# A change to a kernel

A Trainium2 kernel in raw Bass. Each change is traced through the code before it is run; then its result is given, and at the end why.

## The inputs

From the reference program:

~~~python
D_MODEL = 1024
BATCH = 1
SEQ = 512
DEPTH = 1
CHUNK = 64
Q_BLOCK = 128
HEAD_DIM = 64
N_RET_HEADS = 8
N_FOX_HEADS = 8
RET_WIDTH = N_RET_HEADS * HEAD_DIM
FOX_WIDTH = N_FOX_HEADS * HEAD_DIM
MIX_WIDTH = RET_WIDTH + FOX_WIDTH
N_MEM = 256
N_XATTN_HEADS = 4
XATTN_HEAD_DIM = D_MODEL // N_XATTN_HEADS
D_FF = -(-8 * D_MODEL // (3 * 256)) * 256
ROPE_BASE = 10000.0
EPS = 1e-6
NEG_INF = -1e30
IN_SIZES = (RET_WIDTH, RET_WIDTH, RET_WIDTH, RET_WIDTH, FOX_WIDTH, FOX_WIDTH, FOX_WIDTH, N_FOX_HEADS)
IN_WIDTH = sum(IN_SIZES)
MIX_WIDTH_2 = D_MODEL
ATT_WIDTH = MIX_WIDTH_2 // 2
POOL_WIDTH = MIX_WIDTH_2 - ATT_WIDTH
N_Q_HEADS = ATT_WIDTH // HEAD_DIM
N_KV_HEADS = 2
Q_PER_KV = N_Q_HEADS // N_KV_HEADS
KV_WIDTH = N_KV_HEADS * HEAD_DIM
GRID_W = 64
AXIS_ROPE_DIM = HEAD_DIM // 2
ROPE_THETA = 10000.0
POOL_WINDOWS = (2, 4, 8, 16)
N_POOL_GROUPS = len(POOL_WINDOWS)
POOL_GROUP_DIM = POOL_WIDTH // N_POOL_GROUPS
D_FF_2 = 2816
CONV_W = 3
N_MOD = 6
def setup_inputs(seed=0):
    out = dict(first_inputs(seed))
    for name, value in second_inputs(seed + 1).items():
        if name != "x":
            out[name + "_2"] = value
    return out
def setup_inputs(seed=0):
    import zlib
    import numpy as np
    out = dict(_drawn_inputs(seed))
    spreads = {}
    factors = {'g_mix': 2.838,
     'g_ret_out': 6.593,
     'g_fox_q': 8.0,
     'g_fox_k': 8.0,
     'g_xattn': 8.0,
     'g_mem': 8.0,
     'g_xq': 8.0,
     'g_xk': 8.0,
     'g_ffn': 4.169,
     'b_ada_2': 6.301,
     'norm1_g_2': 8.0,
     'q_norm_g_2': 29.671,
     'k_norm_g_2': 27.635,
     'pool_scale_2': 4.209,
     'norm2_g_2': 23.591,
     'conv_b_2': 51.153}
    for name, (base, spread) in spreads.items():
        noise = np.random.default_rng([zlib.crc32(name.encode()), seed]).standard_normal(out[name].shape)
        drawn = base * np.exp(spread * noise) if base else spread * noise
        out[name] = __import__('jax').numpy.asarray(drawn.astype(out[name].dtype))
    for name, factor in factors.items():
        out[name] = (out[name] * factor).astype(out[name].dtype)
    return out
~~~

## The kernel

This version passes the check below. Parts that the changes do not touch are left out, as marked.

~~~python
from contextlib import ExitStack
import numpy as np
import concourse.bass as bass
from concourse import mybir
F32 = mybir.dt.float32
F32R = mybir.dt.float32r
ALU = mybir.AluOpType
ACT = mybir.ActivationFunctionType
AX = mybir.AxisListType
P = 128
T = 512
D = 1024
KT = D // P
TT = T // P
COLS = 256
HEAD = 64
# ... lines 17 to 30 left out
PAD = 8
PADDED = T + 2 * PAD
STREAM = [("mix_fm", 10), ("mix_tm", 4), ("memk", 4), ("memv", 4), ("out", 4), ("xq", 4), ("xo", 4),
          ("ffn", FT), ("down", 12), ("in2", 6), ("out2", 4), ("ffn2", FT), ("down2", 12)]
PAIRS = [("mix_fm", 10), ("mix_tm", 4), ("memk", 4), ("memv", 4), ("out", 4), ("xq", 4), ("xo", 4),
# ... lines 36 to 44 left out
SLAB0 = firsts(STREAM)
PAIR0 = firsts(PAIRS)
# ... lines 47 to 51 left out
C_EPS, C_EPS64, C_ONE, C_MEAN_D, C_MEAN_X, C_HALF = range(6)
def build(nc, w_slabs, x_t, mem_t, par_d, con_d, wff_d, rope1_d, rope2_d, decay_d, sel_d, rcnt_d, ada_d, out_t):
    with ExitStack() as ctx:
        at = [-(-nc.sbuf_base // 64) * 64]
        def sb(name, shape, dt=F32, offset=None):
            size = 4 * int(np.prod(shape[1:]))
            if offset is None:
                offset = at[0]
                at[0] += -(-size // 64) * 64
            return nc.alloc_sbuf_tensor_at(name, shape, dt, offset=offset)
# ... lines 62 to 66 left out
        xh = sb("xh", [P, KT, T], F32R)
        xl_at = at[0]
        xl = sb("xl", [P, KT, T], F32R)
        ret_raw = sb("ret_raw", [P, 4, T], offset=xl_at)
        raw = [sb(f"raw{i}", [P, KT, COLS]) for i in range(2)]
        whi = [sb(f"whi{i}", [P, KT, COLS], F32R) for i in range(2)]
        wlo = [sb(f"wlo{i}", [P, KT, COLS], F32R) for i in range(2)]
# ... lines 74 to 78 left out
        warm = sb("warm", [P, 1])
# ... lines 80 to 84 left out
        tail = at[0]
        def rg_sb(name, shape, kib, dt=F32):
            return sb(name, shape, dt, offset=region + int(kib * 1024))
# ... lines 88 to 119 left out
        fl = rg_sb("fl", [P, FT, T], 44, F32R)
        adar = [sb(f"adar{i}", [P, KT, P], offset=tail + 4096 * i) for i in range(2)]
        adacc = [sb(f"adacc{i}", [P, P], offset=tail + 8192 + 512 * i) for i in range(2)]
        assert tail + 8192 + 1024 <= nc.sbuf_usable_end, (tail + 9216, nc.sbuf_usable_end)
        q2 = rg_sb("q2", [P, 4, T], 0)
        k2 = rg_sb("k2", [P, T], 8)
        v2 = rg_sb("v2", [P, TT, P], 10)
# ... lines 127 to 135 stand in the diff
        k2l = rg_sb("k2l", [P, T], 14, F32R)
        v_fm = rg_sb("v_fm", [P, T], 58)
# ... lines 138 to 143 stand in the diff
        def ccol(i, n=1):
            return con[:, CONSTS["cols"] + i:CONSTS["cols"] + i + n]
        def ring(step, name):
            c = 8 * (step % 4) + 2 * ("max", "bias", "sum", "inverse").index(name)
            return small[:, c:c + 2]
        q_scale, eps_rows, mem_scale, token_root = small[:, 32:64], small[:, 48:52], small[:, 52:54], small[:, 56:60]
        def pcol(name, i=0):
            return par[:, PARAMS[name] + i:PARAMS[name] + i + 1]
        def f(a):
            return a.bitcast(F32)
# ... lines 154 to 157 left out
        wlo_ready = sem("wlo_ready")
        slab_done = sem("slab_done")
        pair_free = sem("pair_free")
# ... lines 161 to 171 left out
        tables_in = sem("tables_in")
# ... lines 173 to 181 left out
        ATT = "scores negmax exp norm tp pt pv hi lo"
        fox = sems("fox", ATT)
        xat = sems("xat", ATT)
        gqa = sems("gqa", ATT)
        xkn = sems("xkn", "sq stat var sd out vsd vscale")
        xqn = sems("xqn", "sq stat var sd")
        qkn = sems("qkn", "sq cp stat sd k out hi lo")
# ... lines 189 to 194 left out
        def _(sp):
# ... lines 196 to 207 left out
            sp.dma_start(wff[:, :, :], wff_d).then_inc(wff_in, 16)
            for u in range(1, 4):
                load_x(u)
            for s in range(2):
                sp.dma_start(raw[s][:, :, :], w_slabs[s]).then_inc(raw_in[s], 16)
            sp.dma_start(rope1[:, :, :], rope1_d).then_inc(mix_tables_in, 16)
            sp.dma_start(sel[:, :], sel_d).then_inc(mix_tables_in, 16)
            for i in range(2):
                sp.dma_start(decay[i][:, :, :], decay_d[i]).then_inc(decay_in[i], 16)
            load_pairs(1, SLAB0["memk"] // 2 + 1)
            for c in range(2, RET_HEADS // 2):
                sp.wait_ge(ret["mul"], 2 * TT * (c - 1))
                sp.dma_start(decay[c % 2][:, :, :], decay_d[c]).then_inc(decay_in[c % 2], 16)
            sp.wait_ge(ret["pv"], RET_HEADS // 2)
            sp.dma_start(memx[:, :, :], mem_t.rearrange("(k p) m -> p k m", p=P)).then_inc(mem_in, 16)
            load_pairs(SLAB0["memk"] // 2 + 1, SLAB0["ffn"] // 2 + 2)
            def load_ada(j, s):
                sp.dma_start(adar[s][:, :, :], ada_d[j]).then_inc(ada_in[s], 16)
            for j in range(2):
                load_ada(j, j)
            with sp.Fori(0, FT // 2) as i:
                for q in range(4):
                    s = q % 2
                    sp.wait_ge(ada["acc"], i * 4 + (q + 1))
                    sp.dma_start(adar[s][:, :, :], ada_d[bass.ds(i * 4 + (q + 2), 1)].rearrange(
                        "o p k n -> (o p) k n")).then_inc(ada_in[s], 16)
                for s in range(2):
                    g = SLAB0["ffn"] + 4 + s
                    sp.wait_ge(wlo_ready, i * 2 + (g - 1))
                    sp.dma_start(raw[s][:, :, :], w_slabs[bass.ds(i * 2 + g, 1)].rearrange(
                        "o p k n -> (o p) k n")).then_inc(raw_in[s], 16)
            first = SLAB0["ffn"] // 2 + 2 + FT // 2
            load_pairs(first, first + 1)
            for j in range(2 * FT + 2, MODS):
                sp.wait_ge(ada["acc"], j - 1)
                load_ada(j, j % 2)
# ... lines 244 to 250 stand in the diff
                sp.wait_ge(pair_free, PAIR0["down2"] + m + 3)
                sp.dma_start(out_v[:, 2 * m:2 * m + 2, :], h[:, 2 * m:2 * m + 2, :]).then_inc(out_done, 16)
            sp.wait_ge(out_done, 4 * 16)
        @block.gpsimd
        def _(pool_e):
            with pool_e.Fori(0, SLABS // 2) as i:
                for s in range(2):
                    pool_e.wait_ge(whi_ready, i * 2 + (s + 1))
                    nc.gpsimd.tensor_tensor(wlo[s][:, :, :], raw[s][:, :, :], f(whi[s][:, :, :]),
                                            ALU.subtract).then_inc(wlo_ready, 1)
        @block.scalar
        def _(act):
            seq = [0]
            def link(ins):
                seq[0] += 1
                ins.then_inc(act_step, 1)
                act.wait_ge(act_step, seq[0])
            def make_hi(g):
                if g >= SLABS:
                    return
                act.wait_ge(raw_in[g % 2], 16 * (g // 2 + 1))
                if g >= 2:
                    act.wait_ge(slab_done, g - 1)
                nc.scalar.activation(whi[g % 2][:, :, :], raw[g % 2][:, :, :], ACT.Copy).then_inc(whi_ready, 1)
            def finish_norm(n, hi, shift, beside):
                act.wait_ge(n["sum"], 1)
                nc.scalar.activation(token_root, att[0][:, 0:TT], ACT.Sqrt, bias=ccol(C_EPS)).then_inc(n["sd"], 1)
# ... lines 278 to 315 left out
            for u in range(4):
                act.wait_ge(slab_done, u + 1)
                for j in range(2):
# ... lines 319 to 322 left out
                    for r in range(4):
                        last = nc.scalar.activation(tmp[t % 2][32 * r:32 * r + 32, :],
# ... lines 325 to 328 left out
            for u in range(4, 8):
# ... lines 330 to 333 left out
                for j in range(2):
                    t = 2 * (u - 4) + j
                    b = lin[2 * (u % 2) + j]
                    dst = (qf if t < 4 else kf)[:, t % 4, :]
                    nc.scalar.activation(squares[t // 4][:, t % 4, :], b[:, :], ACT.Square).then_inc(foxn["sq"], 1)
                    last = nc.scalar.activation(dst, b[:, :], ACT.Copy)
# ... lines 340 to 358 left out
            for u in range(10, 14):
                act.wait_ge(slab_done, u + 1)
                v = vr if u < 12 else vf
                for j in range(2):
                    c0 = (u % 2) * COLS
                    for a in range(2):
                        t = 2 * j + a
                        last = nc.scalar.activation(v[:, t, c0:c0 + COLS], lin[2 * (u % 2) + j][:, a * COLS:(a + 1) * COLS],
# ... lines 367 to 383 left out
            def softmax_act(a, steps, group, tbank, width, blocks, scaled, out, hi_out, extra=None):
                for j in range(steps + 2):
# ... lines 386 to 395 left out
                    if j < steps:
                        act.wait_ge(a["negmax"], j + 1)
                        for e in range(2):
                            n, w = 2 * j + e, width(j)
                            nc.scalar.activation(expd[n % 4][:, 0:w], att[n % 4][:, 0:w], ACT.Exp,
                                                 bias=ring(j, "bias" if scaled else "max")[:, e:e + 1],
                                                 scale=q_scale[:, n:n + 1] if scaled else 1.0,
                                                 accum_out=ring(j, "sum")[:, e:e + 1]).then_inc(a["exp"], 1)
# ... lines 404 to 407 left out
            def fox_hi(c):
                nc.scalar.activation(xh[:, 4 + c, :], lin[2 + c % 2][:, :], ACT.Copy).then_inc(fox["hi"], 1)
            def beside_fox_act(j):
# ... lines 411 to 416 left out
                if 9 <= j < 13:
                    for k in range(2 * (j - 9), 2 * (j - 9) + 2):
                        nc.scalar.activation(memh[:, k, :], memx[:, k, :], ACT.Copy, scale=pcol("g_mem", k)
# ... lines 420 to 426 left out
                    gn_square(u)
                if 0 <= u - 2 < 4:
                    gn_hi(u - 2)
            act.wait_ge(norms["mem"]["sum"], 1)
            nc.scalar.activation(mem_scale, att[1][:, M:M + 2], ACT.Sqrt, bias=ccol(C_EPS)).then_inc(xkn["vsd"], 1)
            for u in range(4):
# ... lines 433 to 445 stand in the diff
            for u in range(4):
# ... lines 447 to 457 stand in the diff
                act.wait_ge(xkn["var"], hd + 1)
                nc.scalar.activation(tmp[hd][:, 0:M], tmp[hd][:, 0:M], ACT.Sqrt).then_inc(xkn["sd"], 1)
            def residual_act(name, n, slabs_per_pair=1, split=None):
                def ahead(u, s):
                    make_hi(SLAB0[name] + u * slabs_per_pair + s + 2)
                if n is not None and split is None:
                    nc.scalar.activation(warm[:, :], ccol(C_ONE), ACT.Sqrt)
                for u in range(4):
                    for s in range(slabs_per_pair - (u == 3)):
                        ahead(u, s)
                    for j in range(2):
# ... lines 469 to 474 stand in the diff
                            act.wait_ge(pair_free, PAIR0[name] + u + 3)
                        if split is not None:
                            hi, gain = split
                            nc.scalar.activation(hi[:, k, :], h[:, k, :], ACT.Copy, scale=pcol(gain, k)).then_inc(n["hi"], 1)
# ... lines 479 to 485 stand in the diff
                g = SLAB0["xq"] + u
                p = PAIR0["xq"] + u
                act.wait_ge(slab_done, g + 1)
                for j in range(2):
                    t = 2 * u + j
                    b = lin[2 * (p % 2) + j]
                    nc.scalar.activation(squares[t // 4][:, t % 4, :], b[:, :], ACT.Square).then_inc(xqn["sq"], 1)
                    last = nc.scalar.activation(qx[:, t, :], b[:, :], ACT.Copy, scale=pcol("g_xq", j))
                last.then_inc(pair_free, 1)
                make_hi(g + 2)
            act.wait_ge(xqn["var"], 1)
            nc.scalar.activation(q_scale[:, 0:16], q_scale[:, 0:16], ACT.Sqrt, scale=float(M)).then_inc(xqn["sd"], 1)
            def xat_hi(hd):
                for j in range(2):
                    nc.scalar.activation(xah[:, 2 * hd + j, :], lin[2 + j][:, :], ACT.Copy).then_inc(xat["hi"], 1)
            softmax_act(xat, 8, 2, lin[0:2], lambda j: M, lambda j: 2, True,
                        lambda n: probt[0][:, 2 * (n // 4 % 2):2 * (n // 4 % 2) + 2, P * (n % 4):P * (n % 4 + 1)], xat_hi)
            residual_act("xo", norms["ffn"], split=(xh, "g_ffn"))
            act.wait_ge(norms["ffn"]["sum"], 1)
            nc.scalar.activation(rstd[:, :], att[0][:, :], ACT.Sqrt, bias=ccol(C_EPS)).then_inc(norms["ffn"]["sd"], 1)
            with act.Fori(0, FT // 2) as i:
                for s in range(2):
                    g = SLAB0["ffn"] + s
                    act.wait_ge(ffn["g"], i * 2 + (s + 1))
                    nc.scalar.activation(tmp[s][:, :], tmp[s][:, :], ACT.Silu).then_inc(ffn["act"], 1)
                    act.wait_ge(raw_in[s], i * 16 + 16 * (g // 2 + 2))
                    nc.scalar.activation(whi[s][:, :, :], raw[s][:, :, :], ACT.Copy).then_inc(whi_ready, 1)
                    act.wait_ge(ffn["y"], i * 2 + (s + 1))
                    nc.scalar.activation(fh[:, bass.ds(i * 2 + s, 1), :].rearrange("p o t -> p (o t)"),
# ... lines 515 to 536 stand in the diff
                        act.wait_ge(qkn["out"], t - 3)
# ... lines 538 to 578 stand in the diff
                        lambda n: probt[n % 2][:, :, P * (n // 2 % 4):P * (n // 2 % 4 + 1)], gqa_hi,
                        beside_gqa_act)
            residual_act("out2", norms["norm2"])
            finish_norm(norms["norm2"], xhi, 3 * KT, lambda: make_hi(SLAB0["ffn2"] + 1))
            with act.Fori(0, FT // 2) as i:
                for s in range(2):
                    g = SLAB0["ffn2"] + s
                    p = (PAIR0["ffn2"] + s) % 2
                    act.wait_ge(slab_done, i * 2 + (g + 1))
                    act.wait_ge(ffn2["pc"], i * 2 + (s + 1))
                    for j in range(2):
                        nc.scalar.activation(tmp[2 * s + j][:, :], lin[2 * p + j][:, :], ACT.Identity,
                                             scale=convp[s][:, 4 * j + 1:4 * j + 2], bias=convp[s][:, 4 * j + 3:4 * j + 4]
                                             ).then_inc(ffn2["cv"], 1)
                    act.wait_ge(raw_in[s], i * 16 + 16 * (g // 2 + 2))
                    nc.scalar.activation(whi[s][:, :, :], raw[s][:, :, :], ACT.Copy).then_inc(whi_ready, 1)
# ... lines 595 to 597 left out
                    nc.scalar.activation(fh[:, bass.ds(i * 2 + s, 1), :].rearrange("p o t -> p (o t)"),
                                         tmp[2 * s + 1][:, :], ACT.Copy).then_inc(ffn2["hi"], 1)
            residual_act("down2", None, 3)
        @block.vector
        def _(dve):
            seq = [0]
            def link(ins):
                seq[0] += 1
                ins.then_inc(dve_step, 1)
                dve.wait_ge(dve_step, seq[0])
            def accumulate(n, u, tiles=(0, 1), last=1):
                for j in tiles:
# ... lines 610 to 616 left out
                    ins = nc.vector.tensor_tensor(rstd[:, :], rstd[:, :], square[:, :], ALU.add)
# ... lines 618 to 653 left out
                    nc.vector.tensor_tensor(wffl[:, :, :], wff[:, :, :], f(wffh[:, :, :]), ALU.subtract).then_inc(ff["lo"], 1)
# ... lines 655 to 661 left out
            for j in range(2):
                ins = nc.vector.tensor_tensor(rope1[:, j, :], rope1[:, j, :], rstd[:, :], ALU.mult)
# ... lines 664 to 680 left out
            for u in range(4):
                for j in range(2):
                    t = 2 * u + j
                    dst = (qr if t < 4 else kr)[:, t % 4, :]
                    dve.wait_ge(rope["copy"], t + 1)
                    ins = nc.vector.tensor_tensor(dst, lin[2 * (u % 2) + j][:, :], rope1[:, 0, :], ALU.mult)
# ... lines 687 to 700 left out
            for t in range(8):
                dst = (qf if t < 4 else kf)[:, t % 4, :]
                sd = squares[t // 4][:, t % 4, :]
# ... lines 704 to 725 left out
                nc.vector.tensor_tensor(xl[:, c, :], tmp[c % 2][:, :], f(xh[:, c, :]), ALU.subtract).then_inc(ret["lo"], 1)
# ... lines 727 to 738 left out
            def softmax_dve(a, steps, group, width, scaled, lo_out, extra=None):
                for j in range(steps + 2):
                    if j < steps:
                        for e in range(2):
                            n = 2 * j + e
                            dve.wait_ge(a["scores"], n + 1)
                            last = nc.vector.tensor_reduce(ring(j, "max")[:, e:e + 1], att[n % 4][:, 0:width(j)], AX.X,
                                                           ALU.max, negate=True)
                        if scaled:
                            link(last)
                            last = nc.vector.tensor_tensor(ring(j, "bias"), ring(j, "max"), q_scale[:, 2 * j:2 * j + 2], ALU.mult)
# ... lines 750 to 802 left out
            def residual(name, n, scale=None, slabs_per_pair=1, split=None, beside=None):
# ... lines 804 to 810 left out
                for u in range(4):
                    p = PAIR0[name] + u
                    for j in range(2):
# ... lines 814 to 819 left out
                        if scale is None:
                            ins = nc.vector.tensor_tensor(h[:, k, :], b[:, :], h[:, k, :], ALU.add)
                        else:
                            ins = nc.vector.scalar_tensor_tensor(h[:, k, :], b[:, :], scale(k), h[:, k, :], ALU.mult, ALU.add)
# ... lines 824 to 842 left out
            for t in range(TT):
                last = nc.vector.tensor_scalar(var[:, :, t], means[:, :, t], eps_rows[:, t:t + 1], None, ALU.add)
# ... lines 845 to 847 left out
            def xat_lo(hd):
                for j in range(2):
                    dve.wait_ge(xat["hi"], 2 * hd + j + 1)
                    last = nc.vector.tensor_tensor(xal[:, 2 * hd + j, :], lin[2 + j][:, :], f(xah[:, 2 * hd + j, :]), ALU.subtract)
# ... lines 852 to 856 left out
            def ada_step(wait_in, wait_mm, s, wait_step):
                wait_in()
                wait_mm()
                for k in range(KT):
                    if k == 0:
                        ins = nc.vector.tensor_scalar(adacc[s][:, :], adar[s][:, 0, :], cact[:, 0:1], None, ALU.mult)
                    else:
                        wait_step(k)
                        ins = nc.vector.scalar_tensor_tensor(adacc[s][:, :], adar[s][:, k, :], cact[:, k:k + 1],
                                                             adacc[s][:, :], ALU.mult, ALU.add)
                    ins.then_inc(ada["step"] if k < KT - 1 else ada["acc"], 1)
            with dve.Fori(0, FT // 2) as i:
                for s in range(2):
                    p = (PAIR0["ffn"] + s) % 2
                    dve.wait_ge(slab_done, i * 2 + (SLAB0["ffn"] + s + 1))
                    nc.vector.tensor_tensor(tmp[s][:, :], lin[2 * p][:, :], rstd[:, :], ALU.mult).then_inc(ffn["g"], 1)
                    nc.vector.tensor_tensor(tmp[2 + s][:, :], lin[2 * p + 1][:, :], rstd[:, :], ALU.mult).then_inc(pair_free, 1)
                    for q in range(2 * s, 2 * s + 2):
# ... lines 875 to 877 left out
                        if q == 2 * s:
                            dve.wait_ge(ffn["act"], i * 2 + (s + 1))
                            dve.wait_ge(pair_free, i * 2 + (PAIR0["ffn"] + s + 3))
                            nc.vector.tensor_tensor(tmp[2 + s][:, :], tmp[s][:, :], tmp[2 + s][:, :], ALU.mult).then_inc(ffn["y"], 1)
                    dve.wait_ge(ffn["hi"], i * 2 + (s + 1))
                    nc.vector.tensor_tensor(fl[:, bass.ds(i * 2 + s, 1), :].rearrange("p o t -> p (o t)"), tmp[2 + s][:, :],
                                            f(fh[:, bass.ds(i * 2 + s, 1), :].rearrange("p o t -> p (o t)")),
                                            ALU.subtract).then_inc(ffn["lo"], 1)
# ... lines 886 to 890 left out
            def modulation():
                dve.wait_ge(ada["mm"], MODS + 2)
                link(nc.vector.tensor_tensor(mod[:, :], att[3][:, 0:MODS], par[:, PARAMS["b_ada"]:PARAMS["b_ada"] + MODS], ALU.add))
                for base, g in ((1, "norm1"), (4, "norm2")):
                    m = mod[:, base * KT:(base + 1) * KT]
                    ins = nc.vector.scalar_tensor_tensor(m, m, 1.0, par[:, PARAMS[g]:PARAMS[g] + KT], ALU.add, ALU.mult)
                ins.then_inc(ada["mod"], 1)
                dve.wait_ge(ada["mod"], 1)
            last_steps(2 * FT)
            residual("down", norms["norm1"], slabs_per_pair=3,
                     beside=lambda u: {1: lambda: last_steps(2 * FT + 2), 2: modulation}.get(u, lambda: None)())
            finish_norm(norms["norm1"], lambda k: mod[:, KT + k:KT + k + 1], xhi, xlo, shift=0)
# ... lines 903 to 934 stand in the diff
                dve.wait_ge(qkn["cp"], t + 1)
                ins = nc.vector.scalar_tensor_tensor(dst, b[:, :], pcol(name), rope2[:, 0, :], ALU.mult, ALU.mult)
                if t in (0, 2, 4):
                    ins.then_inc(pair_free, 1)
                link(nc.vector.scalar_tensor_tensor(tmp[t % 4][:, :], tmp[t % 4][:, :], pcol(name + "_sw"), rope2[:, 1, :],
                                                    ALU.mult, ALU.mult))
                nc.vector.tensor_tensor(dst, dst, tmp[t % 4][:, :], ALU.add).then_inc(qkn["out"], 1)
                if t == 2:
# ... lines 943 to 970 stand in the diff
            softmax_dve(gqa, 16, 4, lambda j: T, True, gqa_lo, beside_gqa_dve)
            residual("out2", norms["norm2"], scale=lambda k: mod[:, 2 * KT + k:2 * KT + k + 1])
            finish_norm(norms["norm2"], lambda k: mod[:, 4 * KT + k:4 * KT + k + 1], xhi, xlo, shift=3 * KT)
            with dve.Fori(0, FT // 2) as i:
                for s in range(2):
                    p = (PAIR0["ffn2"] + s) % 2
# ... lines 977 to 980 left out
                    for j, (t, b) in enumerate(((tg, bg), (tv, bv))):
                        dve.wait_ge(ffn2["cv"], i * 4 + (2 * s + j + 1))
                        nc.vector.scalar_tensor_tensor(t[:, 1:T], b[:, 0:T - 1], convp[s][:, 4 * j:4 * j + 1], t[:, 1:T],
                                                       ALU.mult, ALU.add).then_inc(ffn2["tap"], 1)
                    dve.wait_ge(ffn2["tap"], i * 6 + (3 * s + 1))
                    nc.vector.scalar_tensor_tensor(tg[:, 0:T - 1], bg[:, 1:T], convp[s][:, 2:3], tg[:, 0:T - 1],
                                                   ALU.mult, ALU.add).then_inc(ffn2["tap"], 1)
                    dve.wait_ge(ffn2["tap"], i * 6 + (3 * s + 2))
                    nc.vector.scalar_tensor_tensor(tv[:, 0:T - 1], bv[:, 1:T], convp[s][:, 6:7], tv[:, 0:T - 1],
                                                   ALU.mult, ALU.add).then_inc(pair_free, 1)
                    dve.wait_ge(pair_free, i * 2 + (PAIR0["ffn2"] + s + 3))
# ... lines 992 to 995 left out
                    nc.vector.tensor_tensor(fl[:, bass.ds(i * 2 + s, 1), :].rearrange("p o t -> p (o t)"),
                                            tmp[2 * s + 1][:, :],
                                            f(fh[:, bass.ds(i * 2 + s, 1), :].rearrange("p o t -> p (o t)")),
                                            ALU.subtract).then_inc(ffn2["lo"], 1)
            residual("down2", None, scale=lambda k: mod[:, 5 * KT + k:5 * KT + k + 1], slabs_per_pair=3)
        @block.tensor
        def _(pe):
            def three(out, whi_, wlo_, xhi_, xlo_, first, last):
                nc.tensor.matmul(out, whi_, xhi_, start=first, stop=False)
                nc.tensor.matmul(out, whi_, xlo_, start=False, stop=False)
                return nc.tensor.matmul(out, wlo_, xhi_, start=False, stop=last)
# ... lines 1007 to 1026 left out
            def first_pair(name, ready=None, order=range(KT), between=None, **kw):
                g, p = SLAB0[name], PAIR0[name]
                for s in range(2):
                    pe.wait_ge(wlo_ready, g + s + 1)
                    pe.wait_ge(pair_free, p + s + 1)
                    if s == 1 and between is not None:
                        between()
                    slab_fm((g + s) % 2, p + s, ready=ready if s == 0 else None, order=order, **kw).then_inc(slab_done, 1)
# ... lines 1035 to 1113 left out
            def attention(a, steps, group, tbank, scores, blocks, values, free, between=None):
# ... lines 1115 to 1118 left out
                for j in range(steps + 2):
                    if j < steps:
# ... lines 1121 to 1123 left out
                        pair = [scores(n) for n in (2 * j, 2 * j + 1)]
                        for i, ops in enumerate(zip(*pair)):
                            for out, lhs, rhs in ops:
                                last = i == len(pair[0]) - 1
# ... lines 1128 to 1251 left out
                nc.tensor.matmul(att[3][:, col], adacc[s][:, :], ccol(C_ONE), start=True, stop=True).then_inc(ada["mm"], 1)
            nc.tensor.matmul(att[2][:, 0:1], ident, ccol(C_ONE), start=True, stop=True).then_inc(ada["mm"], 2)
# ... lines 1254 to 1265 left out
            def down(name, parts, beside=None):
                g, p = SLAB0[name], PAIR0[name]
                for m in range(4):
                    pe.wait_ge(pair_free, p + m + 1)
                    for c in range(3):
                        s = (3 * m + c) % 2
                        ks = range(8 * c, min(8 * c + 8, FT))
                        pe.wait_ge(wlo_ready, g + 3 * m + c + 1)
# ... lines 1274 to 1283 left out
                        mm.then_inc(slab_done, 1)
# ... lines 1285 to 1291 left out
            def head_stats(first):
                for c in range(first, first + 2):
                    pe.wait_ge(qkn["sq"], c + 2)
                    for t in range(TT):
                        col = 2 * (TT * c + t)
                        mm = nc.tensor.matmul(att[3][:, col:col + 2], squares[(c + 1) // 4][:, (c + 1) % 4, P * t:P * (t + 1)],
                                              ccol(C_HALF, 2), start=True, stop=True)
                mm.then_inc(qkn["stat"], 1)
            g, p = SLAB0["in2"], PAIR0["in2"]
            for u in range(5):
# ... lines 1302 to 1310 stand in the diff
                    for t in range(TT):
# ... lines 1312 to 1326 stand in the diff
                    pe.wait_ge(qkn["lo"], (3, 3, 4, 5)[c])
                if n == 2:
                    pe.wait_ge(qkn["sd"], 2)
                qh, ql = (q[r:r + HEAD, c, P * t:P * (t + 1)] for q in (q2h, q2l))
                kh, kl = k2h[r:r + HEAD, :], k2l[r:r + HEAD, :]
# ... lines 1332 to 1350 stand in the diff
            project("ffn2", slab_fm, first=2)
            down("down2", ffn2)
def rope_rows(angle_rows):
    c, s = np.cos(angle_rows.astype(np.float64)), np.sin(angle_rows.astype(np.float64))
    out = np.zeros((P, 2, T), np.float32)
    out[:, 0] = np.concatenate([c, c, c, c])
    out[:, 1] = np.concatenate([-s, s, -s, s])
    return out
def constants():
    pos = np.arange(T, dtype=np.float32)
    inv = (10000.0 ** (-np.arange(0, HEAD, 2, dtype=np.float64) / HEAD)).astype(np.float32)
    rope1 = rope_rows(inv[:, None] * pos[None, :])
    axis = HEAD // 2
# ... lines 1364 to 1376 left out
    src, dst = np.arange(P)[:, None], np.arange(T)[None, :]
# ... lines 1378 to 1384 left out
    rcnt = np.broadcast_to((1.0 / cnt)[None], (P, 4, T))
# ... lines 1386 to 1388 left out
def slabs_of(inputs):
    def fm(w, cols):
        return w.reshape(-1, P, w.shape[1]).transpose(1, 0, 2)[:, :, cols]
    def run(w, lo, hi):
        return [fm(w, np.arange(c, c + COLS)) for c in range(lo, hi, COLS)]
    def paired(a, b):
        return [np.concatenate([fm(a, np.arange(j * P, (j + 1) * P)), fm(b, np.arange(j * P, (j + 1) * P))], axis=2)
                for j in range(FT)]
    def down(w):
        padded = np.concatenate([w, np.zeros((3 * KT * P - FF, D), w.dtype)])
        return [fm(padded[c * KT * P:(c + 1) * KT * P], np.arange(m * COLS, (m + 1) * COLS))
                for m in range(4) for c in range(3)]
    g = {n: np.asarray(inputs[n])[0] for n in inputs if n.startswith("w_")}
    w = g["w_in"]
    out = []
    for lo in (0, 512, 2048, 2560, 1536, 1024, 3072):
        out += run(w, lo, lo + 512)
    out += run(g["w_xkv"], 0, 2 * D) + run(g["w_out"], 0, D) + run(g["w_xq"], 0, D) + run(g["w_xo"], 0, D)
    out += paired(g["w_gate"], g["w_up"]) + down(g["w_down"])
# ... lines 1408 to 1414 stand in the diff
    rows = np.concatenate([np.concatenate([np.arange(hd * HEAD, (hd + 1) * HEAD) for hd in GQA_ORDER]), np.arange(512, D)])
    out += run(g["w_out_2"][rows], 0, D)
    out += paired(g["w_up_2"][:, :FF], g["w_up_2"][:, FF:]) + down(g["w_down_2"])
    assert len(out) == SLABS
    return np.stack(out)
def params_of(inputs):
    a = {n: np.asarray(inputs[n]) for n in inputs}
# ... lines 1422 to 1460 left out
~~~

## The check

Each version is built for the chip and then run in the instruction-level simulator with its race detector on. The run must end, and the outputs must be finite and agree with the reference within bounds. A version can fail by a data race, a semaphore race, a deadlock, NaN or inf, wrong values, a read of memory that it has not written, or a refusal by the build. The simulator fills memory that was never written with NaN and refuses most reads of bytes that still belong to an earlier tile. The race detector takes semaphore waits and drains, with what follows from them, as order. Queue order serves between TensorE's matmuls and transposes, except in the row-tile case below; on another engine it does not order a compute instruction's write after an earlier compute instruction's read, whatever the distance. It also counts as data races, when nothing orders them, two engines on one PSUM bank and 32-partition quadrant, reads included; two matmuls from different row tiles of one tiling mode into one bank and quadrant; and two Pool instructions in which different Q7 cores both read or both write the same 16 partitions, the cores being counted from each operand's start partition. A wait on an engine's compute instruction covers its earlier compute instructions. Most reads of SBUF or PSUM bytes last written under another tensor's name are refused, padding included.

## Change 1, to the kernel above

~~~diff
--- before.py
+++ after.py
@@ -127,9 +127,9 @@
         upool = rg_sb("upool", [P, 4, PADDED], 12)
         poolh = rg_sb("poolh", [P, 4, T], 24, F32R)
         pooll = rg_sb("pooll", [P, 4, T], 32, F32R)
-        rcnt = rg_sb("rcnt", [P, 4, T], 40)
-        win = [rg_sb(f"win{i}", [P, PADDED], 48 + 3 * i) for i in range(2)]
-        pooled = [rg_sb(f"pooled{i}", [P, T], 54 + 2 * i) for i in range(2)]
+        rcnt = [rg_sb(f"rcnt{i}", [P, T], kib) for i, kib in enumerate((40, 42, 56, 20.5))]
+        win = [sb(f"win{i}", [P, PADDED], offset=tail + 4 * PADDED * i) for i in range(2)]
+        pooled = [sb(f"pooled{i}", [P, T], offset=tail + 4 * (2 * PADDED + T * i)) for i in range(2)]
         q2h = rg_sb("q2h", [P, 4, T], 40, F32R)
         q2l = rg_sb("q2l", [P, 4, T], 48, F32R)
         k2h = rg_sb("k2h", [P, T], 12, F32R)
@@ -138,6 +138,7 @@
         rope2 = rg_sb("rope2", [P, 2, T], 60)
         lin = [ctx.enter_context(nc.psum_tensor(f"lin{i}", [P, T], F32)) for i in range(4)]
         att = [ctx.enter_context(nc.psum_tensor(f"att{i}", [P, T], F32)) for i in range(4)]
+        pool_banks = [lin[0:2], att[0:2]]
         def cst(name):
             return con[:, CONSTS[name]:CONSTS[name] + P]
         ident, blk64, mean_d, mask = (cst(n) for n in ("ident", "blk64", "mean_d", "mask"))
@@ -244,7 +245,8 @@
             load_pairs(first + 1, SLAB0["in2"] // 2 + 1)
             sp.wait_ge(slab_done, SLAB0["in2"])
             sp.dma_start(rope2[:, :, :], rope2_d).then_inc(tables_in, 16)
-            sp.dma_start(rcnt[:, :, :], rcnt_d).then_inc(tables_in, 16)
+            for q in range(4):
+                sp.dma_start(rcnt[q][:, :], rcnt_d[:, q, :]).then_inc(tables_in, 16)
             load_pairs(SLAB0["in2"] // 2 + 1, SLABS // 2)
             out_v = out_t.rearrange("(k p) t -> p k t", p=P)
             for m in range(4):
@@ -433,13 +435,13 @@
                 g = SLAB0["memk"] + u
                 p = PAIR0["memk"] + u
                 act.wait_ge(slab_done, g + 1)
+                make_hi(g + 2)
                 for j in range(2):
                     t = 2 * u + j
                     b = lin[2 * (p % 2) + j]
                     nc.scalar.activation(squares[0][:, u, j * M:(j + 1) * M], b[:, 0:M], ACT.Square).then_inc(xkn["sq"], 1)
                     last = nc.scalar.activation(kx[:, t, :], b[:, 0:M], ACT.Copy, scale=pcol("g_xk", j))
                 last.then_inc(pair_free, 1)
-                make_hi(g + 2)
                 if u == 0:
                     act.wait_ge(xkn["vscale"], 1)
                 group_norm(u)
@@ -447,11 +449,11 @@
                 g = SLAB0["memv"] + u
                 p = PAIR0["memv"] + u
                 act.wait_ge(slab_done, g + 1)
+                make_hi(g + 2)
                 for b in range(2):
                     last = nc.scalar.activation(vx[:, b, u * COLS:(u + 1) * COLS], lin[2 * (p % 2)][:, b * COLS:(b + 1) * COLS],
                                                 ACT.Copy, scale=mem_scale[:, b:b + 1])
                 last.then_inc(pair_free, 1)
-                make_hi(g + 2)
                 if u < 2:
                     group_norm(4 + u)
             for hd in range(X_HEADS):
@@ -469,6 +471,8 @@
                         if n is None:
                             continue
                         k = 2 * u + j
+                        if split is not None and u == 3 and j == 1:
+                            ahead(3, slabs_per_pair - 1)
                         if j == 0:
                             act.wait_ge(half_added, RESIDUALS[name] + u + 1)
                         else:
@@ -479,7 +483,7 @@
                         if u >= 2 and j == 0:
                             act.wait_ge(n["acc"], u - 1)
                         nc.scalar.activation(tmp[2 * (u % 2) + j][:, :], h[:, k, :], ACT.Square).then_inc(n["sq"], 1)
-                if n is None or split is not None:
+                if n is None:
                     ahead(3, slabs_per_pair - 1)
             residual_act("out", norms["xattn"], split=(xah, "g_xattn"))
             for u in range(4):
@@ -515,22 +519,26 @@
                                          tmp[2 + s][:, :], ACT.Copy).then_inc(ffn["hi"], 1)
             residual_act("down", norms["norm1"], 3)
             finish_norm(norms["norm1"], xhi, 0, lambda: make_hi(SLAB0["in2"] + 1))
-            act.wait_ge(pool["u"], 1)
-            for u in range(2):
+            def pool_in(pair, u):
                 p = PAIR0["in2"] + u
                 act.wait_ge(slab_done, SLAB0["in2"] + u + 1)
-                for j in range(2):
-                    last = nc.scalar.activation(upool[:, 2 * u + j, PAD:PAD + T], lin[2 * (p % 2) + j][:, :], ACT.Copy)
+                act.wait_ge(pair_free, p + 2)
+                for j in range(2):
+                    last = nc.scalar.activation(upool[:, 2 * pair + j, PAD:PAD + T], lin[2 * (p % 2) + j][:, :], ACT.Copy)
                 last.then_inc(pair_free, 1)
-                make_hi(SLAB0["in2"] + u + 2)
-            for q in range(4):
+            def pooled_hi(q):
                 act.wait_ge(pool["pooled"], q + 1)
                 nc.scalar.activation(poolh[:, q, :], pooled[q % 2][:, :], ACT.Copy).then_inc(pool["hi"], 1)
-            for u in range(2, 5):
+            act.wait_ge(pool["u"], 1)
+            pool_in(0, 0)
+            make_hi(SLAB0["in2"] + 2)
+            for q in range(2):
+                pooled_hi(q)
+            for u in range(1, 4):
                 p = PAIR0["in2"] + u
                 act.wait_ge(slab_done, SLAB0["in2"] + u + 1)
-                for j in range(1 if u == 2 else 2):
-                    t = 0 if u == 2 else 2 * (u - 3) + j + 1
+                for j in range(1 if u == 1 else 2):
+                    t = 0 if u == 1 else 2 * (u - 2) + j + 1
                     b = lin[2 * (p % 2) + j]
                     nc.scalar.activation(squares[t // 4][:, t % 4, :], b[:, :], ACT.Square).then_inc(qkn["sq"], 1)
                     if t >= 4:
@@ -538,41 +546,44 @@
                     for r in range(4):
                         last = nc.scalar.activation(tmp[t % 4][32 * r:32 * r + 32, :],
                                                     b[32 * (r ^ 1):32 * (r ^ 1) + 32, :], ACT.Copy)
-                    if u == 2:
+                    if u == 1:
                         last = nc.scalar.activation(v_fm[:, :], lin[2 * (p % 2) + 1][:, :], ACT.Copy)
                     last.then_inc(qkn["cp"], 1)
-                if u < 4:
-                    make_hi(SLAB0["in2"] + u + 2)
-                if u == 3:
+                make_hi(SLAB0["in2"] + u + 2)
+                if u == 2:
                     act.wait_ge(qkn["stat"], 2)
                     nc.scalar.activation(v2[:, :, :], att[1][:, :].rearrange("p (a n) -> p a n", a=TT), ACT.Copy)
                     nc.scalar.activation(rstd[:, :], att[0][:, :], ACT.Sqrt, bias=ccol(C_EPS)).then_inc(qkn["sd"], 1)
-                    for t in (1, 2):
+                if u >= 2:
+                    for t in (2 * u - 3, 2 * u - 2):
                         act.wait_ge(qkn["out"], t + 1)
                         nc.scalar.activation(q2h[:, t - 1, :], q2[:, t - 1, :], ACT.Copy).then_inc(qkn["hi"], 1)
+                if u == 2:
                     act.wait_ge(qkn["k"], 1)
                     nc.scalar.activation(k2h[:, :], k2[:, :], ACT.Copy).then_inc(qkn["hi"], 1)
-            def pool_out(pair):
+            act.wait_ge(qkn["stat"], 4)
+            nc.scalar.activation(q_scale, att[3][:, 0:32], ACT.Sqrt, scale=float(HEAD), bias=ccol(C_EPS64)).then_inc(qkn["sd"], 1)
+            nc.scalar.activation(warm[:, :], ccol(C_ONE), ACT.Exp)
+            pool_in(1, 4)
+            def pool_out(pair, banks):
                 if pair == 0:
                     act.wait_ge(pool["mm"], 1)
                 else:
                     act.wait_ge(slab_done, SLAB0["in2"] + 6)
-                for q in range(2 * pair, 2 * pair + 2):
-                    p = PAIR0["pool"] + pair
-                    nc.scalar.activation(xh[:, 4 + q, :], lin[2 * (p % 2) + q % 2][:, :], ACT.Copy, scale=pcol("pool_scale", q)
+                for j in range(2):
+                    q = 2 * pair + j
+                    nc.scalar.activation(xh[:, 4 + q, :], banks[j][:, :], ACT.Copy, scale=pcol("pool_scale", q)
                                          ).then_inc(pool["hi"], 1)
-            pool_out(0)
-            act.wait_ge(qkn["stat"], 4)
-            nc.scalar.activation(q_scale, att[3][:, 0:32], ACT.Sqrt, scale=float(HEAD), bias=ccol(C_EPS64)).then_inc(qkn["sd"], 1)
-            nc.scalar.activation(warm[:, :], ccol(C_ONE), ACT.Exp)
             def beside_gqa_act(j):
-                if j == 0:
-                    pool_out(1)
-                if 1 <= j < 3:
-                    make_hi(SLAB0["out2"] + j - 1)
-                if 3 <= j < 5:
-                    act.wait_ge(qkn["out"], j + 1)
-                    nc.scalar.activation(q2h[:, j - 1, :], q2[:, j - 1, :], ACT.Copy).then_inc(qkn["hi"], 1)
+                if j == 1:
+                    pool_out(0, pool_banks[0])
+                if j == 3:
+                    make_hi(SLAB0["out2"])
+                if j in (8, 14):
+                    pooled_hi(2 if j == 8 else 3)
+                if j == 17:
+                    make_hi(SLAB0["out2"] + 1)
+                    pool_out(1, pool_banks[1])
             def gqa_hi(c):
                 nc.scalar.activation(xh[:, c, :], lin[c % 2][:, :], ACT.Copy).then_inc(gqa["hi"], 1)
             softmax_act(gqa, 16, 4, lin[2:4], lambda j: T, lambda j: TT, True,
@@ -903,32 +914,31 @@
             link(nc.vector.memset(upool[:, :, 0:PAD], 0.0))
             nc.vector.memset(upool[:, :, PAD + T:PADDED], 0.0).then_inc(pool["u"], 1)
             def pool_lo(q):
-                dve.wait_ge(pool["hi"], q + 1)
+                dve.wait_ge(pool["hi"], (1, 2, 5, 6)[q])
                 nc.vector.tensor_tensor(pooll[:, q, :], pooled[q % 2][:, :], f(poolh[:, q, :]), ALU.subtract
                                         ).then_inc(pool["lo"], 1)
-            dve.wait_ge(tables_in, 32)
-            for q in range(4):
-                dve.wait_ge(pair_free, PAIR0["in2"] + q // 2 + 3)
-                src, span, lo = upool[:, q, :], 1, 0
-                for lv in range(q + 1):
-                    dst = win[lv % 2]
+            def window(q, levels):
+                for lv in levels:
                     if lv == 0:
-                        lo, hi = 1, PADDED
-                        link(nc.vector.tensor_tensor(dst[:, lo:hi], src[:, 0:PADDED - 1], src[:, 1:PADDED], ALU.add))
+                        src, lo, hi = upool[:, q, :], 1, PADDED
+                        link(nc.vector.tensor_tensor(win[0][:, lo:hi], src[:, 0:PADDED - 1], src[:, 1:PADDED], ALU.add))
                     else:
                         d = 2 ** (lv - 1)
-                        link(nc.vector.tensor_tensor(dst[:, lo + d:hi - d], src[:, lo:hi - 2 * d], src[:, lo + 2 * d:hi],
-                                                     ALU.add))
-                        lo, hi = lo + d, hi - d
-                    src = dst
+                        src, lo, hi = win[(lv - 1) % 2], 2 * d, PADDED + 1 - 2 * d
+                        link(nc.vector.tensor_tensor(win[lv % 2][:, lo:hi], src[:, lo - d:hi - d], src[:, lo + d:hi + d], ALU.add))
+            def window_mean(q):
                 t = pooled[q % 2]
-                link(nc.vector.tensor_tensor(t[:, :], src[:, PAD:PAD + T], rcnt[:, q, :], ALU.mult))
+                link(nc.vector.tensor_tensor(t[:, :], win[q % 2][:, PAD:PAD + T], rcnt[q][:, :], ALU.mult))
                 nc.vector.tensor_tensor(t[:, :], t[:, :], upool[:, q, PAD:PAD + T], ALU.subtract).then_inc(pool["pooled"], 1)
-                if q >= 1:
-                    pool_lo(q - 1)
-            pool_lo(3)
+            dve.wait_ge(tables_in, 5 * 16)
+            dve.wait_ge(pair_free, PAIR0["in2"] + 3)
+            for q in range(2):
+                window(q, range(q + 1))
+                window_mean(q)
+            for q in range(2):
+                pool_lo(q)
             for t in range(5):
-                p = PAIR0["in2"] + (2 if t == 0 else 3 + (t - 1) // 2)
+                p = PAIR0["in2"] + (1 if t == 0 else 2 + (t - 1) // 2)
                 b = lin[2 * (p % 2) + (0 if t == 0 else (t - 1) % 2)]
                 dst = k2[:, :] if t == 0 else q2[:, t - 1, :]
                 name = "k_norm" if t == 0 else "q_norm"
@@ -943,28 +953,38 @@
                     dve.wait_ge(qkn["sd"], 1)
                     link(nc.vector.reciprocal(rstd[:, :], rstd[:, :]))
                     nc.vector.tensor_tensor(k2[:, :], k2[:, :], rstd[:, :], ALU.mult).then_inc(qkn["k"], 1)
-                    for i, (lo, full, hi) in enumerate([(q2l[:, 0, :], q2[:, 0, :], q2h[:, 0, :]),
-                                                        (q2l[:, 1, :], q2[:, 1, :], q2h[:, 1, :]),
-                                                        (k2l[:, :], k2[:, :], k2h[:, :])]):
-                        dve.wait_ge(qkn["hi"], i + 1)
+                if t in (2, 4):
+                    tiles = [(q2l[:, i, :], q2[:, i, :], q2h[:, i, :]) for i in (t - 2, t - 1)]
+                    if t == 2:
+                        tiles.append((k2l[:, :], k2[:, :], k2h[:, :]))
+                    for i, (lo, full, hi) in enumerate(tiles):
+                        dve.wait_ge(qkn["hi"], i + (1 if t == 2 else 4))
                         nc.vector.tensor_tensor(lo, full, f(hi), ALU.subtract).then_inc(qkn["lo"], 1)
-            def pool_out(pair):
-                for q in range(2 * pair, 2 * pair + 2):
-                    p = PAIR0["pool"] + pair
-                    dve.wait_ge(pool["hi"], 4 + q + 1)
-                    last = nc.vector.scalar_tensor_tensor(xl[:, 4 + q, :], lin[2 * (p % 2) + q % 2][:, :],
-                                                          pcol("pool_scale", q), f(xh[:, 4 + q, :]), ALU.mult, ALU.subtract)
+            dve.wait_ge(qkn["sd"], 2)
+            link(nc.vector.reciprocal(q_scale, q_scale))
+            def pool_out(pair, banks):
+                for j in range(2):
+                    q = 2 * pair + j
+                    dve.wait_ge(pool["hi"], (3, 4, 7, 8)[q])
+                    last = nc.vector.scalar_tensor_tensor(xl[:, 4 + q, :], banks[j][:, :], pcol("pool_scale", q),
+                                                          f(xh[:, 4 + q, :]), ALU.mult, ALU.subtract)
                 last.then_inc(pair_free, 1)
             def beside_gqa_dve(j):
-                if j == 1:
-                    pool_out(1)
-                if 4 <= j < 6:
-                    dve.wait_ge(qkn["hi"], j)
-                    nc.vector.tensor_tensor(q2l[:, j - 2, :], q2[:, j - 2, :], f(q2h[:, j - 2, :]), ALU.subtract
-                                            ).then_inc(qkn["lo"], 1)
-            pool_out(0)
-            dve.wait_ge(qkn["sd"], 2)
-            link(nc.vector.reciprocal(q_scale, q_scale))
+                if j == 2:
+                    pool_out(0, pool_banks[0])
+                    dve.wait_ge(pair_free, PAIR0["in2"] + 4 + 3)
+                if j in (3, 4, 5):
+                    window(2, [j - 3])
+                if j in (8, 9):
+                    window(3, [j - 8])
+                if j in (11, 12):
+                    window(3, [j - 9])
+                if j in (7, 13):
+                    window_mean(2 if j == 7 else 3)
+                if j in (9, 15):
+                    pool_lo(2 if j == 9 else 3)
+                if j == 17:
+                    pool_out(1, pool_banks[1])
             def gqa_lo(c):
                 dve.wait_ge(gqa["hi"], c + 1)
                 nc.vector.tensor_tensor(xl[:, c, :], lin[c % 2][:, :], f(xh[:, c, :]), ALU.subtract).then_inc(gqa["lo"], 1)
@@ -1302,9 +1322,9 @@
                 pe.wait_ge(wlo_ready, g + u + 1)
                 pe.wait_ge(pair_free, p + u + 1)
                 mm = slab_fm(u % 2, p + u, ready=(lambda k: pe.wait_ge(norms["norm1"]["lo"], k + 1)) if u == 0 else None,
-                             middle=(lambda: head_stats(0)) if u == 4 else None)
+                             middle=(lambda: head_stats(2 * (u - 3))) if u >= 3 else None)
                 mm.then_inc(slab_done, 1)
-                if u == 3:
+                if u == 2:
                     pe.wait_ge(qkn["sq"], 1)
                     nc.tensor.matmul(att[0][:, :], blk64, squares[0][:, 0, :], start=True, stop=True).then_inc(qkn["stat"], 1)
                     pe.wait_ge(qkn["cp"], 1)
@@ -1312,15 +1332,12 @@
                         mm = nc.tensor.transpose(att[1][:, P * t:P * (t + 1)], v_fm[:, P * t:P * (t + 1)], ident)
                     mm.then_inc(qkn["stat"], 1)
             def mix_pool(pair):
-                pe.wait_ge(pair_free, PAIR0["pool"] + pair + 1)
-                for q in range(2 * pair, 2 * pair + 2):
+                for j in range(2):
+                    q = 2 * pair + j
                     pe.wait_ge(pool["lo"], q + 1)
-                    mm = three(lin[2 * ((PAIR0["pool"] + pair) % 2) + q % 2][:, :], whi[1][:, q, 0:P], wlo[1][:, q, 0:P],
+                    mm = three(pool_banks[pair][j][:, :], whi[1][:, q, 0:P], wlo[1][:, q, 0:P],
                                poolh[:, q, :], pooll[:, q, :], True, True)
-                return mm
-            pe.wait_ge(wlo_ready, g + 6)
-            mix_pool(0).then_inc(pool["mm"], 1)
-            head_stats(2)
+                mm.then_inc(slab_done if pair else pool["mm"], 1)
             def gqa_scores(n):
                 c, t, r = n // 8, n // 2 % 4, HEAD * (n % 2)
                 if n % 8 == 0:
@@ -1332,19 +1349,25 @@
                 return [(att[n % 4][:, :], q, k) for q, k in ((qh, kh), (qh, kl), (ql, kh))]
             def gqa_free(c):
                 if c == 0:
-                    pe.wait_ge(pair_free, PAIR0["out2"] + 2)
+                    pe.wait_ge(pair_free, PAIR0["pool"] + 3)
                 if c >= 2:
                     pe.wait_ge(gqa["lo"], c - 1)
             def gqa_between(j):
                 if j == 0:
-                    mix_pool(1).then_inc(slab_done, 1)
-                    pe.wait_ge(pair_free, PAIR0["out2"] + 1)
+                    pe.wait_ge(wlo_ready, g + 6)
+                    pe.wait_ge(pair_free, PAIR0["pool"] + 2)
+                    mix_pool(0)
+                if j == 16:
+                    pe.wait_ge(gqa["exp"], 30)
+                    mix_pool(1)
             attention(gqa, 16, 4, lin[2:4], gqa_scores, lambda j: TT,
                       lambda c: pair_product(lin[c % 2], lambda s, r: v2[:, s, r:r + HEAD], c, False), gqa_free, gqa_between)
             def mixed(k):
                 if k < 4:
                     pe.wait_ge(gqa["lo"], k + 1)
-            first_pair("out2", ready=mixed, order=(4, 5, 6, 7, 0, 1, 2, 3), half=True)
+                elif k >= 6:
+                    pe.wait_ge(pair_free, PAIR0["pool"] + 4)
+            first_pair("out2", ready=mixed, order=(4, 5, 0, 1, 2, 6, 7, 3), half=True)
             project("out2", slab_fm, first=2, half=True)
             token_norm(norms["norm2"])
             first_pair("ffn2", ready=lambda k: pe.wait_ge(norms["norm2"]["lo"], k + 1))
@@ -1408,7 +1431,8 @@
     w = g["w_in_2"]
     q = np.concatenate([hd * HEAD + AXIAL for hd in GQA_ORDER])
     k = 512 + np.concatenate([hd * HEAD + AXIAL for hd in range(2)])
-    out += run(w, 768, 1280) + [fm(w, np.concatenate([k, np.arange(640, 768)])), fm(w, q[:COLS]), fm(w, q[COLS:])]
+    p0, p1 = run(w, 768, 1280)
+    out += [p0, fm(w, np.concatenate([k, np.arange(640, 768)])), fm(w, q[:COLS]), fm(w, q[COLS:]), p1]
     wp = np.zeros((P, KT, COLS), np.float32)
     wp[:, 0:4, 0:P] = g["w_pool_2"].transpose(1, 0, 2)
     out.append(wp)
~~~

### Trace

1. Diff in order.
   - `rcnt` becomes four tiles at 40, 42, 56 and 20.5 KiB; `win` and `pooled` move to `tail`; `pool_banks` is added.
   - SP issues four rcnt DMAs on `tables_in`.
   - ACT: `make_hi` moves earlier in memk, memv and the split residuals.
   - ACT: the in2 sequence is reordered, with `pooled_hi` for q=2, 3 and `pool_out` interleaved into gqa.
   - DVE: `window`, `window_mean`, `pool_lo` and `pool_out` are spread over gqa; the q2l work moves forward.
   - PE: `head_stats`, `mix_pool` and the waits for out2 change.
   - Host: slab order becomes p0, k|v, q0, q1, p1, pool.

2. Space. `upool` is 4*528*4 = 8448 bytes, 12 to 20.25 KiB, so `rcnt[3]` at 20.5 to 22.5 clears it and `poolh` at 24. `win` takes 2*2112 = 4224 bytes and `pooled` 4096, ending at tail+8320, inside the asserted tail+9216. These cover both `adar` and the first 128 bytes of `adacc[0]`. Are the old readers finished? `modulation` waits `ada["mm"]` to MODS+2; PE's matmuls read `adacc` after `ada["acc"]`, so DVE's own reads of `adar` are covered too.

3. Overlaps inside the region. `k2h` (12–14) and `k2l` (14–16) lie over upool rows 0 and 1. Row 2 starts at 12288+4224 = 16512, past 16384, so rows 2 and 3 and their zeroed pads survive. Rows 0 and 1 are last read by `window_mean(1)`; ACT waits `pool["pooled"]` 2 before any `k2h` write, and DVE's `k2l` follows `qkn["hi"]` 3. `q2h[0]` and `q2h[1]` cover `rcnt[0]` and `rcnt[1]`, read before the `qkn["out"]` that ACT awaits. `rcnt[2]` at 56–58 sits between `q2l` (ending at 56) and `v_fm` (58). Lines 88–119, with `expd` and `probt`, are left out.

4. `tables_in`: rope2 gives 16 and rcnt 64, total 80; DVE waits `5 * 16`. Only the full count is used, so DMA completion order is harmless. The DMAs start after `slab_done` reaches SLAB0["in2"], when `down` has read fh and fl.

5. Pair numbering. PAIR0["in2"] = 10+4*6+22+4 = 60 if the unseen part follows the stream; pool is 65 and out2 67 by the old waits. Pair p is free at `pair_free` >= p+3. The frees now come from ACT (60), DVE t=0 (61), t=2 (62), t=4 (63), ACT (64), DVE (65, 66). Can increments of different engines swap? `pool_in` waits p+2, meaning pair p-1 free. DVE waits 63 before its first free. DVE's `pool_out(0)` waits `pool["hi"]` 3 and 4, which ACT raises after `pool_in(1, 4)`. The order is total, so its later wait for 67 also means ACT's free.

6. in2 on ACT and PE. u=0: copy to rows 0 and 1, `make_hi` of in2+2. u=1: t=0 reads lin[2], v reads lin[3]; columns match k|v. u=2: t=1,2 from lin[0:2]; u=3: t=3,4 from lin[2:4]. DVE's `2 + (t - 1) // 2` agrees. PE head_stats(0) in slab 3 needs `sq` 3, given after slab 2; head_stats(2) in slab 4 needs `sq` 5, given after slab 3. `stat` runs 1, 2, 3, 4. No cycle: ACT u=2 waits `out` 3, which needs only its own `cp` 3.

7. `qkn["hi"]`: q2h 0, 1, then k2h gives 1, 2, 3; at u=3, q2h 2, 3 give 4, 5. DVE waits 1, 2, 3 then 4, 5. `lo` matches the old tuple (3, 3, 4, 5). PE's scores into att[3] still follow `sd` 2, after ACT's read of att[3].

8. Window arithmetic. lv0 writes [1:528]. lv1: d=1, [2:527], reading [1:526] and [3:528]. lv2: d=2, [4:525]. lv3: d=4, [8:521], reading [4:517] and [12:525]. The mean reads [8:520] of `win[q % 2]`; lv0 to lv3 alternate 0,1,0,1, so this is the last level. Same bounds as the old recurrence. Across gqa: j=3,4,5 build q=2, j=7 averages, j=8,9,11,12 build q=3, j=13 averages. Each window step is linked, so overwriting win[0] at j=8 follows its linked read at j=7.

9. `pooled[0]` is rewritten at j=7 after `pool_lo(0)` read it. Does anything order that same-engine write after read? Many `link` calls lie between, and a wait on a later DVE instruction covers it; ACT's read was awaited through `pool["hi"]`. The same holds for `pooled[1]` at j=13.

10. `pool["hi"]`: pooled 0, 1 give 1, 2; pool_out(0) at j=1 gives 3, 4; j=8 gives 5; j=14 gives 6; j=17 gives 7, 8. DVE waits (1, 2, 5, 6) and (3, 4, 7, 8). `pool["lo"]` reaches 3 at j=9 and 4 at j=15.

11. PSUM. mix_pool(0) writes lin[0:2] after `pair_free` 67, when pair 64 is free. Attention's product into lin[0:2] waits 68, when DVE has read the pool result. ACT and DVE read a bank in turn through `hi`; the Trainium skill's PSUM page counts reads against reads on one bank and quadrant as a collision, so this matters. mix_pool(1) writes att[0:2] after `exp` 30, covering n=0..29; n=28 and 29 are the last in att[0] and att[1], and n=30, 31 use att[2], att[3]. DVE's maxima precede those exps.

12. Can gqa stall? ACT j=17 waits `slab_done` in2+6 from PE's j=16, which needs ACT j=14 and DVE j=15. The hook placement in `attention` and both softmax bodies is left out. Shown lines do not restrict it to j < steps.

13. Weights. `make_hi(out2)` at j=3 needs slab p1 done, slot 0. `make_hi(out2+1)` at j=17 needs in2+6, raised by mix_pool(1)'s last matmul, which follows the last reader of whi[1].

14. out2 reads k=4,5 with no new wait: pool_out(0) was awaited through 68. k=6,7 wait 69, the free by pool_out(1). k=0..3 wait `gqa["lo"]`. Pair 67 uses lin[2:4], after the transposes' evacuation; pair 68 uses lin[0:2] after k=3 waited `lo` 4. att[0:2] is reused for norm2 after 69.

15. Earlier `make_hi` moves keep their own `raw_in` and `slab_done` waits. In memk u=0, raw slab 16 is loaded after `ret["pv"]` and mem_t, not behind this pair's free. In the split case, u=3 j=1 waits the fourth slab, which needs earlier frees from DVE only.

16. Forecast. Nothing found fails. The riskiest access is mix_pool(1) into att[0:2] during gqa, closed by `pe.wait_ge(gqa["exp"], 30)`; what remains is the unseen hook placement and region map. A pass is expected.

Verdict before the run: it passes the check (chance of passing: 80 in 100).

### Result

The version passed the check.

## Why change 1 passed

A near version failed with a data race:

~~~text
RaceCondition: Single-core race (core 0)
READ(xh_50) without proper synchronization with prior op WRITE(xh_50) which is Activation instruction #570, but this READ is only synchronized with Activation instructions through #568.
Prior Instruction I-1307 : ACT Activation wait:S[slab_done]>=74 out=[dt.float32r@xh_50_set+3072:[[4096, 128], [1, 512]]] in=[dt.float32@att0_set:[[512, 128], [1, 512]], 0, dt.float32@par_59_set+106:[[299, 128], [1, 1]], 0] func=ActivationFunctionType.Copy  update:S[pool_hi]++1
[cut]
~~~

From that version to this one (the hunks that bear on the fault; 6 others are left out):

~~~diff
--- before.py
+++ after.py
@@ -1367,5 +1366,7 @@
                 if k < 4:
                     pe.wait_ge(gqa["lo"], k + 1)
-            first_pair("out2", ready=mixed, order=(4, 5, 6, 7, 0, 1, 2, 3), half=True)
+                elif k >= 6:
+                    pe.wait_ge(pair_free, PAIR0["pool"] + 4)
+            first_pair("out2", ready=mixed, order=(4, 5, 0, 1, 2, 6, 7, 3), half=True)
             project("out2", slab_fm, first=2, half=True)
             token_norm(norms["norm2"])
~~~

The weakest place is the start of `out2`, where PE reads `xh` and `xl` tiles 6 and 7 that `pool_out(1, pool_banks[1])` writes only at j=17. If the unprinted rest of `PAIRS` follows the stream, as step 5 assumed, `PAIR0["out2"]` is 67, so `first_pair` waits `pair_free` 68 for its first slab, which proves `pool_out(0)` only, and 69 just before the second.

The near version read k=6 third, and its `mixed` waited only for k < 4. Its message names the write: offset 3072 = 6*512 of `xh`, from `att0`, after `S[slab_done]>=74`, raising `pool_hi`. That is ACT's q=2 copy in `pool_out(1)`. The part of the message that is shown does not name the reader. The printed hunk changes only PE's `out2` reads, which points to PE's first `out2` slab; DVE's read, in the version printed here, waits `pool["hi"]` 7.

Here `elif k >= 6: pe.wait_ge(pair_free, PAIR0["pool"] + 4)` waits for 69. DVE raises that on its last `xl` write, after waiting `pool["hi"]` 7 and 8, so both ACT copies and both `xl` tiles are covered. The new order only delays the need. The deciding rule, stated by the message and by the Trainium skill's overview (engines run in parallel and synchronize only through semaphores), is that PE needs a wait that reaches the write. A chip run of the unordered read was not run.

The trace in hindsight. The forecast was right. Step 14 decided it: "k=6,7 wait 69, the free by pool_out(1)" is the line that the near version lacked. The count 80, the window bounds and the region bytes agree with the printed lines, and `SLAB0["in2"] + 6` is the 74 of the message; 60, 67, 68 and 69 rest on the unprinted end of `PAIRS`, as step 5 said. Step 16 ranked `mix_pool(1)` into att[0:2] as riskiest, while the near failure lay in step 14's reads. Step 12 rested on unseen hook placement, step 3 on the left-out region map, and step 14's "after the transposes' evacuation" on unprinted lines of `attention`; step 15's "from DVE only" rested on unprinted lines of `residual`. The pass settles these doubts for the simulator only.

To carry over. When a producer is moved late beside another phase, check that the first slab's read of each tile has a wait that reaches that tile's last writer; the wait of an earlier pair, or of the second slab, does not serve.
